# A change to a kernel

A Trainium2 kernel in Tile. Each change is traced through the code before it is run; then its result is given, and at the end why.

## The inputs

From the reference program:

~~~python
D_MODEL = 2048
BATCH = 1
SEQ = 256
DEPTH = 1
N_BRANCH = 4
BRANCH_W = 512
ML_HEADS = 4
ML_DQK = 64
ML_DV = 128
ML_CHUNK = 128
ML_CONV = 3
ATT_WINDOW = (128, 512, 2048)
ATT_DIL = (1, 4, 16)
ATT_NGROUP = 3
ATT_HEADS = 8
ATT_DH = 64
ATT_W = ATT_NGROUP * ATT_HEADS * ATT_DH
SG_CHUNK = 128
SG_GROUPS = 4
SG_DG = BRANCH_W // SG_GROUPS
POOL_WINDOWS = (2, 4, 8, 16)
POOL_DG = BRANCH_W // len(POOL_WINDOWS)
N_EGROUPS = 4
EXP_PER_GROUP = 8
N_EXPERTS = N_EGROUPS * EXP_PER_GROUP
TOP_K = 2
D_EXPERT = 512
MOE_BLOCK = 128
ALPHA = (2.0 * DEPTH) ** 0.25
BETA = (8.0 * DEPTH) ** -0.25
LN_EPS = 1e-5
NEG = -1e30
IN_SIZES = (ML_HEADS * ML_DQK, ML_HEADS * ML_DQK, ML_HEADS * ML_DV, ML_HEADS * ML_DV, 2 * 2 * ML_HEADS,
            ATT_W, ATT_W, ATT_W, BRANCH_W, BRANCH_W, BRANCH_W)
D_IN = sum(IN_SIZES)
IN_SPLITS = tuple(int(c) for c in np.cumsum(IN_SIZES)[:-1])
kernel_name = "hybrid_bidir_mlstm_dilattn_sgmlp_pool_hmoe"
_first_inputs = setup_inputs
~~~

The reference program's inputs, by name, type and shape:

~~~text
x: float32 [1, 256, 2048]
w_in: float32 [1, 2048, 7696]
ml_conv_w: float32 [1, 3, 512]
ml_gate_b: float32 [1, 2, 2, 4]
ml_norm_w: float32 [1, 512]
sg_ln_g: float32 [1, 512]
sg_ln_b: float32 [1, 512]
sg_w: float32 [1, 4, 128, 128]
sg_b: float32 [1, 4, 128]
pool_w: float32 [1, 4, 128, 128]
pool_scale: float32 [1, 512]
w_gate: float32 [1, 2048, 8192]
b_gate: float32 [1, 8192]
w_branch: float32 [1, 4, 512, 2048]
w_out: float32 [1, 2048, 2048]
ln1_g: float32 [1, 2048]
ln1_b: float32 [1, 2048]
w_router_group: float32 [1, 2048, 4]
b_router_group: float32 [1, 4]
w_router_expert: float32 [1, 2048, 32]
b_router_expert: float32 [1, 32]
w_exp_gate: float32 [1, 32, 2048, 512]
w_exp_up: float32 [1, 32, 2048, 512]
w_exp_down: float32 [1, 32, 512, 2048]
ln2_g: float32 [1, 2048]
ln2_b: float32 [1, 2048]
~~~

## The kernel

This version passes the check below. Parts that the changes do not touch are left out, as marked.

~~~python
from contextlib import ExitStack
import concourse.bass as bass
import concourse.tile as tile
from concourse import mybir
from concourse.bass import ds
from concourse.masks import make_identity
from concourse._compat import with_exitstack
F32 = mybir.dt.float32
F32R = mybir.dt.float32r
I32 = mybir.dt.int32
AF = mybir.ActivationFunctionType
OP = mybir.AluOpType
AX = mybir.AxisListType.X
PSUM = bass.MemoryType.PSUM
P = 128
T = 256
D = 2048
KT = D // P
NB = 4
NE = 32
CAP = 64
DE = 512
ALPHA = 2.0 ** 0.25
EPS = 1e-5
NEG = -1e30
# ... lines 26 to 31 stand in the diff
    V, S, G, PE = nc.vector, nc.scalar, nc.gpsimd, nc.tensor
# ... lines 33 to 41 stand in the diff
        return big.tile([P, 4096], dt, tag=tag, name=name)
    def sm(name):
# ... lines 44 to 49 stand in the diff
    G.memset(ones, 1.0)
    upper = glob.tile([P, P], F32, name="upper")
    G.memset(upper, 1.0)
    G.affine_select(upper, upper, pattern=[[1, P]], compare_op=OP.is_gt, fill=0.0, base=0, channel_multiplier=-1)
    rows = glob.tile([84, P], F32, name="rows")
    nc.sync.dma_start(rows[0:64], a["b_gate"].rearrange("(m p) -> m p", p=P))
    nc.sync.dma_start(rows[64:68], a["ml_norm_w"].rearrange("(m p) -> m p", p=P))
    nc.sync.dma_start(rows[68:72], a["pool_scale"].rearrange("(m p) -> m p", p=P))
    nc.sync.dma_start(rows[72:84], a["ml_conv_w"].rearrange("j (m p) -> (j m) p", p=P))
    cols = glob.tile([P, 84], F32, name="cols")
    pt = sm("pt_cols")
    PE.transpose(pt[:, :84], rows, ident[:84, :84])
    V.tensor_copy(cols, pt[:, :84])
    bgate = cols[:, 0:64]
    mlnw = cols[:, 64:68]
    plsc = cols[:, 68:72]
    convw = cols[:, 72:84]
    xh = big_tile("b1", F32R, "xh").rearrange("p (k t) -> p k t", k=KT)
    xl = big_tile("b2", F32R, "xl").rearrange("p (k t) -> p k t", k=KT)
# ... lines 69 to 75 stand in the diff
    def load_split(view, k0, c0, w):
        r = rawp.tile([P, KC, w], F32, tag="raw", name="wraw")
        nc.sync.dma_start(r, view[:, k0:k0 + KC, c0:c0 + w])
        h = splp.tile([P, KC, w], F32R, tag="hi", name="whi")
# ... lines 80 to 90 stand in the diff
                for k in range(KC):
                    kk = k0 + k
                    for i, (wt, x) in enumerate(((h, rh), (h, rl), (l, rh))):
                        PE.matmul(o, wt[:, k, b:b + P], x[:, kk, :],
                                  start=(kk == 0 and i == 0 and (m % 2 == 0)), stop=(kk == nk - 1 and i == 2),
                                  skip_group_check=True)
        return (ps, ps5) if ps5 is not None else ps
    def dense_N(view, nk, c0, rh, rl):
        ps = acc2("ps_n")
        for k0 in range(0, nk, KC):
            h, l = load_split(view, k0, c0, 512)
            for th in range(2):
                o = ps[:, th * 512:(th + 1) * 512]
                for k in range(KC):
                    kk = k0 + k
                    t = slice(th * P, (th + 1) * P)
                    for i, (x, wt) in enumerate(((rh, h), (rh, l), (rl, h))):
                        PE.matmul(o, x[:, kk, t], wt[:, k, :], start=(kk == 0 and i == 0),
                                  stop=(kk == nk - 1 and i == 2))
        return ps
    win = a["w_in"].rearrange("(p k) c -> p k c", p=P)
    wgv = a["w_gate"].rearrange("(p k) c -> p k c", p=P)
# ... lines 113 to 119 stand in the diff
        qk = m5[:, 1032:2056].rearrange("p (m t) -> p m t", m=4)
        vaug = m5[:, 2056:3088].rearrange("p (s h d) -> p s h d", s=2, h=4)
        so = m6[:, 0:1024].rearrange("p (m t) -> p m t", m=4)
# ... lines 123 to 129 stand in the diff
            V.tensor_scalar(qk[:, m], qkp[:, m, 0:256], convw[:, m:m + 1], None, op0=OP.mult)
            for j in (1, 2):
                V.scalar_tensor_tensor(qk[:, m], qkp[:, m, j:j + 256], convw[:, 4 * j + m:4 * j + m + 1], qk[:, m],
                                       op0=OP.mult, op1=OP.add)
        S.activation(m5[:, 1032:2056], m5[:, 1032:2056], AF.Silu)
        V.tensor_scalar(m5[:, 1032:1544], m5[:, 1032:1544], 0.125, None, op0=OP.mult)
        ps = dense_N(win, KT, MV, xh, xl)
        V.memset(vaug[:, :, :, 128:129], 1.0)
        for s in range(2):
            S.activation(vaug[:, s, :, 0:128], ps[:, s * 512:(s + 1) * 512].rearrange("p (h d) -> p h d", h=4), AF.Copy)
        ps, ps5 = dense_T(win, KT, MO, (0, 128, 256, 384, 400), xh, xl, w=528)
        S.activation(m6[:, 0:1024], ps, AF.Sigmoid)
        gs = mix.tile([P, T], F32, name="gs")
        V.tensor_copy(gs[96:128], ps5[96:128, :T])
        NR = 64
        rt = lambda n: mix.tile([NR, T], F32, tag=n, name=n)
        zi, zf = rt("zi"), rt("zf")
        gb = mix.tile([NR, 2], F32, name="gb")
        for t in (zi, zf, gb):
            G.memset(t, 0.0)
        for d in range(2):
            for j, z in enumerate((zi, zf)):
                nc.gpsimd.dma_start(z[32 * d:32 * d + 4], gs[112 + 8 * d + 4 * j:116 + 8 * d + 4 * j])
                nc.gpsimd.dma_start(gb[32 * d:32 * d + 4, j:j + 1], a["ml_gate_b"][d, j].rearrange("(h o) -> h o", o=1))
        V.tensor_scalar(zi, zi, gb[:, 0:1], None, op0=OP.add)
        V.tensor_scalar(zf, zf, gb[:, 1:2], None, op0=OP.add)
        e, w, y, den = rt("e"), rt("w"), rt("y"), rt("den")
        V.scalar_tensor_tensor(e, zf, -1.0, zf, op0=OP.mult, op1=OP.max)
        S.activation(e, e, AF.Exp, scale=-1.0)
        V.tensor_scalar(w, e, 1.0, None, op0=OP.add)
        S.activation(y, w, AF.Ln)
        V.tensor_scalar(w, w, 1.0, None, op0=OP.subtract)
        V.tensor_scalar(den, w, 0.0, None, op0=OP.is_equal)
        V.tensor_tensor(w, w, den, op=OP.add)
        V.tensor_tensor(y, y, den, op=OP.add)
        V.reciprocal(w, w)
        V.tensor_tensor(y, y, w, op=OP.mult)
        V.tensor_tensor(y, y, e, op=OP.mult)
        lf = den
        V.scalar_tensor_tensor(lf, zf, 0.0, y, op0=OP.min, op1=OP.subtract)
        fl2, zi2 = rt("fl2"), rt("zi2")
        for dst, src in ((fl2, lf), (zi2, zi)):
            V.tensor_copy(dst[0:32], src[0:32])
            V.tensor_copy(dst[32:64], src[32:64, ::-1])
        on = rt("on")
        G.memset(on, 1.0)
        bc = rt("w")
        V.tensor_tensor_scan(bc, on, fl2, 0.0, op0=OP.mult, op1=OP.add)
        aa = zi2
        V.tensor_tensor(aa, zi2, bc, op=OP.subtract)
        mm = rt("y")
        V.tensor_tensor_scan(mm, aa, aa, 0.0, op0=OP.max, op1=OP.max)
        flr = rt("e")
        V.tensor_tensor(flr, bc, mm, op=OP.add)
        S.activation(flr, flr, AF.Exp, scale=-1.0)
        arow, nmrow, frow = rt("zi"), rt("zf"), rt("den")
        for dst, src, sc in ((arow, aa, 1.0), (nmrow, mm, -1.0), (frow, flr, 1.0)):
            V.tensor_scalar(dst[0:32], src[0:32], sc, None, op0=OP.mult)
            V.tensor_scalar(dst[32:64], src[32:64, ::-1], sc, None, op0=OP.mult)
        acol = mix.tile([P, 2, NR], F32, name="acol")
        fcol = mix.tile([P, 2, NR], F32, name="fcol")
        for dst, src in ((acol, arow), (fcol, frow)):
            pt = sm("pt_rows")
            for s in range(2):
                PE.transpose(pt[:, s * NR:(s + 1) * NR], src[:, s * P:(s + 1) * P], ident[:NR, :NR])
            V.tensor_copy(dst.rearrange("p s r -> p (s r)"), pt[:, :2 * NR])
        stat = mix.tile([P, 8, 6], F32, name="stat")
        mv = mix.tile([P, 8, 2], F32, name="mv")
        for h in range(4):
            pr = slice(64 * (h % 2), 64 * (h % 2) + 64)
# ... lines 200 to 205 left out
            for d in range(2):
# ... lines 207 to 209 left out
                pT = {}
# ... lines 211 to 222 left out
                for t in range(2):
                    src = [s for s in range(2) if (s <= t if d == 0 else s >= t)]
# ... lines 225 to 242 left out
        epsc = glob.tile([P, 1], F32, name="epsc")
# ... lines 244 to 247 left out
        for h in range(4):
            pt = sm("pt_h")
# ... lines 250 to 255 left out
            V.scalar_tensor_tensor(yt, pt[:, :T], mlnw[:, h:h + 1], so[:, h], op0=OP.mult, op1=OP.mult)
            split(yh[:, 0, h], yl[:, 0, h], yt)
        u = m6[:, 2048:3072].rearrange("p (m t) -> p m t", m=4)
        ps = dense_T(win, KT, SU, (0, 128, 256, 384), xh, xl)
        S.activation(m6[:, 2048:3072], ps, AF.Gelu_apprx_tanh)
        sgw = mix.tile([P, 4, P], F32, name="sgw")
        nc.gpsimd.dma_start(sgw, a["sg_wT"])
        brow = mix.tile([1, 512], F32, name="brow")
        lng = mix.tile([P, 512], F32, name="lng")
        lnb = mix.tile([P, 512], F32, name="lnb")
        bsb = mix.tile([P, 512], F32, name="bsb")
        for dst, nm in ((lng, "sg_ln_g"), (lnb, "sg_ln_b"), (bsb, "sg_b")):
            r = mix.tile([1, 512], F32, tag="brow", name="brow")
            nc.gpsimd.dma_start(r, a[nm].rearrange("(o c) -> o c", o=1))
            G.partition_broadcast(dst, r)
        ps = dense_N(win, KT, SV, xh, xl)
        v = m6[:, 3072:4096].rearrange("p (s c) -> p s c", s=2)
        S.activation(m6[:, 3072:4096], ps, AF.Gelu_apprx_tanh)
        sstat = mix.tile([P, 2, 6], F32, name="sstat")
        smv = mix.tile([P, 2, 2], F32, name="smv")
        srs = mix.tile([P, 2], F32, name="srs")
        for c in range(2):
            V.bn_stats(sstat[:, c], v[:, c])
            V.bn_aggr(smv[:, c], sstat[:, c])
        S.activation(srs, smv[:, :, 1], AF.Sqrt, bias=epsc)
        V.reciprocal(srs, srs)
        for c in range(2):
            V.tensor_scalar(v[:, c], v[:, c], smv[:, c, 0:1], srs[:, c:c + 1], op0=OP.subtract, op1=OP.mult)
            V.tensor_tensor(v[:, c], v[:, c], lng, op=OP.mult)
            V.tensor_tensor(v[:, c], v[:, c], lnb, op=OP.add)
        for g in range(4):
            pm = sm("ps_mix")
            for c in range(2):
                PE.matmul(pm[:, c * P:(c + 1) * P], v[:, c, g * P:(g + 1) * P], sgw[:, g], start=True, stop=True)
            yt = mix.tile([P, T], F32, tag="yt", name="yt", bufs=2)
            for c in range(2):
                V.tensor_tensor(yt[:, c * P:(c + 1) * P], pm[:, c * P:(c + 1) * P], bsb[:, g * P:(g + 1) * P], op=OP.add)
            V.tensor_tensor(yt, yt, u[:, g], op=OP.mult)
            split(yh[:, 2, g], yl[:, 2, g], yt)
        pw = mix.tile([P, 4, P], F32, name="pw")
        nc.gpsimd.dma_start(pw, a["pool_w"].rearrange("g c d -> c g d"))
        ti = mix.tile([P, T], F32, name="ti")
        G.iota(ti, pattern=[[1, T]], base=0, channel_multiplier=0, allow_small_or_imprecise_dtypes=True)
        pp = mix.tile([P, 4, 272], F32, name="pp")
        G.memset(pp, 0.0)
        ps = dense_T(win, KT, PP, (0, 128, 256, 384), xh, xl)
        S.activation(pp[:, :, 8:264], ps.rearrange("p (m t) -> p m t", m=4), AF.Copy)
        for g in range(4):
            h = 1 << g
            cnt = mix.tile([P, T], F32, tag="cnt", name="cnt", bufs=2)
            ct = mix.tile([P, T], F32, tag="ct", name="ct", bufs=2)
            V.tensor_scalar(cnt, ti, float(h), float(T), op0=OP.add, op1=OP.min)
            V.tensor_scalar(ct, ti, float(h), 0.0, op0=OP.subtract, op1=OP.max)
            V.tensor_tensor(cnt, cnt, ct, op=OP.subtract)
            V.reciprocal(cnt, cnt)
            src, n = pp[:, g], 272
            w = 1
            while w < 2 * h:
                n -= w
                nx = mix.tile([P, 272], F32, tag="win", name="win", bufs=2)
                V.tensor_tensor(nx[:, :n], src[:, :n], src[:, w:w + n], op=OP.add)
                src, w = nx, 2 * w
            dd = mix.tile([P, T], F32, tag="dd", name="dd", bufs=2)
            V.tensor_tensor(dd, src[:, 8 - h:8 - h + T], cnt, op=OP.mult)
            V.tensor_tensor(dd, dd, pp[:, g, 8:264], op=OP.subtract)
            po = sm("ps_pool")
            PE.matmul(po[:, :T], pw[:, g], dd, start=True, stop=True)
# ... lines 323 to 329 stand in the diff
        jrow = att.tile([P, T], F32, name="jrow")
        G.iota(jrow.rearrange(perm_o, **pk), pattern=[[1, 4], [4, 4], [16, 16]], base=0, channel_multiplier=0,
               allow_small_or_imprecise_dtypes=True)
        nd = att.tile([P, 2, 512], F32, name="nd")
        pt = sm("pt_j")
        for s in range(2):
            PE.transpose(pt[:, s * P:(s + 1) * P], jrow[:, s * P:(s + 1) * P], ident)
# ... lines 337 to 354 stand in the diff
                                       op0=OP.mult, op1=OP.add)
        qa = big_tile("b5", F32, "qa").rearrange("p (m t) -> p m t", m=16)
        ka = big_tile("b6", F32, "ka").rearrange("p (m t) -> p m t", m=16)
        va = att.tile([P, 3, 2, 512], F32, name="va")
        for g in range(3):
            ps = dense_T(win, KT, AV + 512 * g, (0, 128, 256, 384), xh, xl)
            vT = att.tile([P, 4, T], F32, tag="vT", name="vT")
            for m in range(4):
                S.activation(vT[:, m].rearrange(perm_o, **pk), ps[:, m * T:(m + 1) * T].rearrange(perm_i, **pk), AF.Copy)
            for s in range(2):
                pt = sm("pt_v")
                for m in range(4):
                    PE.transpose(pt[:, m * P:(m + 1) * P], vT[:, m, s * P:(s + 1) * P], ident)
                S.activation(va[:, g, s], pt, AF.Copy)
            ps = dense_T(win, KT, AK + 512 * g, (0, 128, 256, 384), xh, xl)
            for m in range(4):
                V.tensor_copy(ka[:, 4 * g + m].rearrange(perm_o, **pk), ps[:, m * T:(m + 1) * T].rearrange(perm_i, **pk))
            ps = dense_T(win, KT, AQ + 512 * g, (0, 128, 256, 384), xh, xl)
            for m in range(4):
                S.activation(qa[:, 4 * g + m].rearrange(perm_o, **pk), ps[:, m * T:(m + 1) * T].rearrange(perm_i, **pk),
                             AF.Copy, scale=0.125)
        for hp in range(4):
            pso = sm("ps_o")
            for h in (2 * hp, 2 * hp + 1):
                pr = slice(64 * (h % 2), 64 * (h % 2) + 64)
                for s in range(2):
                    own = slice(s * P, (s + 1) * P)
                    pss = sm("ps_att")
                    for g, (o, n) in enumerate(((0, T), (T, P), (T + P, P))):
                        PE.matmul(pss[:, o:o + n], qa[pr, 4 * g + hp, own], ka[pr, 4 * g + hp, slice(0, T) if g == 0 else own],
                                  start=True, stop=True)
                    sc = att.tile([P, 512], F32, tag="sc", name="sc", bufs=2)
                    V.scalar_tensor_tensor(sc, nd[:, s], 2.0 ** (-(h + 1) / 3.0), pss, op0=OP.mult, op1=OP.add)
                    st = att.tile([P, 4], F32, tag="st", name="st", bufs=4)
                    V.tensor_reduce(st[:, 0:1], sc, axis=AX, op=OP.max, negate=True)
                    S.activation(sc, sc, AF.Exp, bias=st[:, 0:1], accum_out=st[:, 1:2])
                    V.reciprocal(st[:, 2:3], st[:, 1:2])
                    V.tensor_scalar(sc, sc, st[:, 2:3], None, op0=OP.mult)
                    ptp = sm("pt_p")
                    for b in range(4):
                        PE.transpose(ptp[:, b * P:(b + 1) * P], sc[:, b * P:(b + 1) * P], ident)
                    pT = att.tile([P, 512], F32, tag="pT", name="pT", bufs=2)
                    S.activation(pT, ptp, AF.Copy)
                    for b, (g, kt) in enumerate(((0, 0), (0, 1), (1, s), (2, s))):
                        PE.matmul(pso[pr, own], va[:, g, kt, 64 * h:64 * h + 64], pT[:, b * P:(b + 1) * P],
                                  start=(b == 0), stop=(b == 3))
            yt = att.tile([P, T], F32, tag="yta", name="yta", bufs=2)
            V.tensor_copy(yt.rearrange(perm_i, **pk), pso[:, :T].rearrange(perm_o, **pk))
            split(yh[:, 1, hp], yl[:, 1, hp], yt)
        mh = big_tile("b5", F32R, "mh").rearrange("p (k t) -> p k t", k=KT)
        ml = big_tile("b6", F32R, "ml").rearrange("p (k t) -> p k t", k=KT)
        for db in range(4):
            mer = att.tile([P, 4 * T], F32, tag="mer", name="mer", bufs=2)
            for i, n in enumerate((0, 2, 3, 1)):
                ps = dense_T(wgv, KT, n * D + 512 * db, (0, 128, 256, 384), xh, xl)
                sig = att.tile([P, 4 * T], F32, tag="sig", name="sig", bufs=2)
                for m in range(4):
                    e = n * 16 + db * 4 + m
                    S.activation(sig[:, m * T:(m + 1) * T], ps[:, m * T:(m + 1) * T], AF.Sigmoid, bias=bgate[:, e:e + 1])
                wb = a["w_branch"][n].rearrange("(k p) c -> p k c", p=P)
                ps = dense_T(wb, 4, 512 * db, (0, 128, 256, 384), yh[:, n], yl[:, n])
                if i == 0:
                    V.tensor_tensor(mer, sig, ps, op=OP.mult)
                else:
# ... lines 419 to 446 stand in the diff
            o = x1[:, s, 512 * c:512 * (c + 1)]
            V.scalar_tensor_tensor(o, xn[:, s, 512 * c:512 * (c + 1)], ALPHA, ps[:, 512 * s:512 * (s + 1)],
# ... lines 449 to 478 stand in the diff
    pt = sm("pt_lg")
    for s in range(2):
        PE.transpose(pt[:, s * 36:(s + 1) * 36], lgT[:, s * P:(s + 1) * P], ident[:36, :36])
    V.tensor_copy(lg.rearrange("p s c -> p (s c)"), pt[:, :72])
    i8 = rt.tile([P, 8], F32, name="i8")
    G.iota(i8, pattern=[[1, 8]], base=0, channel_multiplier=0, allow_small_or_imprecise_dtypes=True)
    r1 = lambda n: rt.tile([P, 2, 1], F32, name=n)
    def bc(t, n):
        return t.to_broadcast([P, 2, n])
    def first_max(src, n, nm):
        mx = r1("mx" + nm)
        V.tensor_reduce(mx, src, axis=AX, op=OP.max)
        eq = rt.tile([P, 2, n], F32, name="eq" + nm)
        V.tensor_tensor(eq, src, bc(mx, n), op=OP.is_equal)
        iv = i8[:, None, :n].to_broadcast([P, 2, n])
        V.scalar_tensor_tensor(eq, eq, -64.0, iv, op0=OP.mult, op1=OP.add)
        ix = r1("ix" + nm)
        V.tensor_reduce(ix, eq, axis=AX, op=OP.min)
        V.tensor_scalar(ix, ix, 64.0, None, op0=OP.add)
        oh = rt.tile([P, 2, n], F32, name="oh" + nm)
        V.tensor_tensor(oh, iv, bc(ix, n), op=OP.is_equal)
        return oh, mx
    goh, gmx = first_max(lg[:, :, 0:4], 4, "g")
    pe4 = rt.tile([P, 2, 4], F32, name="pe4")
    V.tensor_tensor(pe4, lg[:, :, 0:4], bc(gmx, 4), op=OP.subtract)
    S.activation(pe4, pe4, AF.Exp)
    psel = r1("psel")
    V.tensor_reduce(psel, pe4, axis=AX, op=OP.add)
    V.reciprocal(psel, psel)
    le4 = rt.tile([P, 2, 4, 8], F32, name="le4")
    for s in range(2):
        V.tensor_tensor(le4[:, s], lg[:, s, 4:36].rearrange("p (g e) -> p g e", g=4),
                        goh[:, s, :, None].to_broadcast([P, 4, 8]), op=OP.mult)
    le = rt.tile([P, 2, 8], F32, name="le")
    V.tensor_reduce(le, le4.rearrange("p s g e -> p s e g"), axis=AX, op=OP.add)
    oh1, mx1 = first_max(le, 8, "a")
    le2 = rt.tile([P, 2, 8], F32, name="le2")
    V.scalar_tensor_tensor(le2, oh1, NEG, le, op0=OP.mult, op1=OP.add)
    oh2, mx2 = first_max(le2, 8, "b")
    ex, w1s, w2s = r1("ex"), r1("w1s"), r1("w2s")
    V.tensor_tensor(ex, mx2, mx1, op=OP.subtract)
    S.activation(ex, ex, AF.Exp)
    V.tensor_scalar(w1s, ex, 1.0, None, op0=OP.add)
    V.reciprocal(w1s, w1s)
    V.tensor_tensor(w2s, ex, w1s, op=OP.mult)
    V.tensor_tensor(w1s, w1s, psel, op=OP.mult)
    V.tensor_tensor(w2s, w2s, psel, op=OP.mult)
    ohs = rt.tile([P, 2, 8], F32, name="ohs")
    V.tensor_tensor(ohs, oh1, oh2, op=OP.add)
    V.tensor_tensor(oh1, oh1, bc(w1s, 8), op=OP.mult)
    V.tensor_tensor(oh2, oh2, bc(w2s, 8), op=OP.mult)
    V.tensor_tensor(oh1, oh1, oh2, op=OP.add)
    asg = rt.tile([P, 2, NE], F32, name="asg")
    wts = rt.tile([P, 2, NE], F32, name="wts")
    for dst, src in ((asg, ohs), (wts, oh1)):
        for s in range(2):
            V.tensor_tensor(dst[:, s].rearrange("p (g e) -> p g e", g=4), goh[:, s, :, None].to_broadcast([P, 4, 8]),
                            src[:, s, None, :].to_broadcast([P, 4, 8]), op=OP.mult)
    pp_ = sm("ps_pos")
    PE.matmul(pp_[:, 0:32], upper, asg[:, 0], start=True, stop=True)
    PE.matmul(pp_[:, 32:64], ones, asg[:, 0], start=True, stop=False)
    PE.matmul(pp_[:, 32:64], upper, asg[:, 1], start=False, stop=True)
    PE.matmul(pp_[:, 64:96], ones, asg[:, 0], start=True, stop=False)
    PE.matmul(pp_[:, 64:96], ones, asg[:, 1], start=False, stop=True)
    pos = rt.tile([P, 2, NE], F32, name="pos")
    V.scalar_tensor_tensor(pos.rearrange("p s e -> p (s e)"), pp_[:, 0:64], 1.0, asg.rearrange("p s e -> p (s e)"),
                           op0=OP.add, op1=OP.mult)
    V.tensor_scalar(pos, pos, 1.0, None, op0=OP.subtract)
    cnt = rt.tile([1, NE + 1], I32, name="cnt")
    V.tensor_copy(cnt[:, 0:NE], pp_[0:1, 64:96])
# ... lines 549 to 628 stand in the diff
        V.tensor_copy(pcol[:, 1, :, None], wts[:, :, ds(e, 1)])
        oh = ex_p.tile([P, 2, CAP], F32, tag="oh", name="oh_l", bufs=2)
        ow = ex_p.tile([P, 2, CAP], F32, tag="ow", name="ow_l", bufs=2)
# ... lines 632 to 638 stand in the diff
                for s in range(2):
                    PE.matmul(pd[:, j * CAP:(j + 1) * CAP], x1k[:, s, k + j], oh[:, s], start=(s == 0), stop=(s == 1))
            V.tensor_copy(xe[:, k:k + 8].rearrange("p k c -> p (k c)"), pd)
        gu = acc2("gu_l")
        for wv, o0 in ((w1v, 0), (w3v, 512)):
            for k0 in range(0, KT, 2):
                wt = ring.tile([P, 1024], F32, tag="er", name="er_l")
                nc.sync.dma_start(wt, wv[ds(e, 1), :, k0 * DE:(k0 + 2) * DE].rearrange("e p f -> (e p) f"))
# ... lines 647 to 660 stand in the diff
            PE.transpose(pt[:CAP, s * P:(s + 1) * P], ow[:, s], ident)
        cb = ex_p.tile([P, 2 * P], F32, tag="cb", name="cb_l", bufs=2)
        V.tensor_copy(cb[:CAP], pt[:CAP, :2 * P])
        for hf in range(2):
            py = acc2("py_l")
            for k in range(4):
                wt = ring.tile([P, 1024], F32, tag="er", name="er_l")
                nc.sync.dma_start(wt, w2v[ds(e, 1), :, k, hf * 1024:(hf + 1) * 1024].rearrange("e p c -> (e p) c"))
# ... lines 669 to 675 stand in the diff
                    pc = sm("ps_cl")
# ... lines 677 to 694 stand in the diff
def _layout(inputs):
    import numpy as _np
    arr = {n: _np.asarray(inputs[n])[0] for n in _SAME}
    arr["sg_b"] = arr["sg_b"].reshape(-1)
    x = _np.asarray(inputs["x"])[0]
    arr["x"] = x
    arr["xT"] = x.T
    arr["sg_wT"] = _np.asarray(inputs["sg_w"])[0].transpose(2, 0, 1)
    return {n: _np.ascontiguousarray(v) for n, v in arr.items()}
def kernel(**inputs):
    import numpy as _np
    import concourse.bacc as _bacc
    import concourse.tile as _tile
    from concourse import mybir as _mybir
    from concourse.bass_utils import run_bass_kernel_spmd as _run
    nc = _bacc.Bacc("TRN2", target_bir_lowering=False, num_devices=1)
    arrays, args = {}, {}
    for name, v in _layout(inputs).items():
        arrays[f"in_{name}_dram"] = v
        args[name] = nc.dram_tensor(f"in_{name}_dram", v.shape, _mybir.dt.from_np(v.dtype), kind="ExternalInput").ap()
    out = nc.dram_tensor("out_0_dram", (T, D), F32, kind="ExternalOutput").ap()
# ... lines 716 to 718 left out
    return r.results[0]["out_0_dram"].reshape(1, T, D)
~~~

## The check

Each version is built for the chip and then run in the instruction-level simulator with its race detector on. The run must end, and the outputs must be finite and agree with the reference within bounds. A version can fail by a data race, a semaphore race, a deadlock, NaN or inf, wrong values, a read of memory that it has not written, or a refusal by the build. The simulator fills memory that was never written with NaN and refuses most reads of bytes that still belong to an earlier tile. Tile gives a tile its slot at its first write; tiles of one tag take their slots in the order in which the code first writes them, while other ready work may be reordered; a deadlock over slots is found when the kernel is built. The race detector takes semaphore waits and drains, with what follows from them, as order. Queue order serves between TensorE's matmuls and transposes, except in the row-tile case below; on another engine it does not order a compute instruction's write after an earlier compute instruction's read, whatever the distance. It also counts as data races, when nothing orders them, two engines on one PSUM bank and 32-partition quadrant, reads included; two matmuls from different row tiles of one tiling mode into one bank and quadrant; and two Pool instructions in which different Q7 cores both read or both write the same 16 partitions, the cores being counted from each operand's start partition. A wait on an engine's compute instruction covers its earlier compute instructions. Most reads of SBUF or PSUM bytes last written under another tensor's name are refused, padding included.

## Change 1, to the kernel above

~~~diff
--- before.py
+++ after.py
@@ -26,6 +26,7 @@
 MQ, MV, MO, AQ, AK, AV, SU, SV, PP = 0, 512, 1024, 1552, 3088, 4624, 6160, 6672, 7184
 KC = 2
 RAWN, SPLN = 8, 3
+RING, LATE = 30, 8
 @with_exitstack
 def kernel_body(ctx: ExitStack, tc: tile.TileContext, a, out):
     nc = tc.nc
@@ -33,9 +34,10 @@
     def pool(name, bufs=1, **kw):
         return ctx.enter_context(tc.tile_pool(name=name, bufs=bufs, **kw))
     glob = pool("glob")
-    rawp = pool("rawp", RAWN)
-    splp = pool("splp", SPLN)
-    big = pool("big")
+    dense = ctx.enter_context(ExitStack())
+    big = dense.enter_context(tc.tile_pool(name="big", bufs=1))
+    rawp = dense.enter_context(tc.tile_pool(name="rawp", bufs=RAWN))
+    splp = dense.enter_context(tc.tile_pool(name="splp", bufs=SPLN))
     pacc = pool("pacc", 2, space=PSUM)
     psm = pool("psm", 4, space=PSUM)
     def big_tile(tag, dt, name):
@@ -44,6 +46,9 @@
         return psm.tile([P, 512], F32, tag="sm", name=name)
     def acc2(name):
         return pacc.tile([P, 1024], F32, tag="acc", name=name)
+    wr = glob.tile([P, KT, 36], F32, name="wr")
+    nc.gpsimd.dma_start(wr[:, :, 0:4], a["w_router_group"].rearrange("(k p) c -> p k c", p=P))
+    nc.gpsimd.dma_start(wr[:, :, 4:36], a["w_router_expert"].rearrange("(k p) c -> p k c", p=P))
     ident = glob.tile([P, P], F32, name="ident")
     make_identity(nc, ident)
     ones = glob.tile([P, P], F32, name="ones")
@@ -69,7 +74,7 @@
     def split(hi, lo, src):
         S.activation(hi, src, AF.Copy)
         V.tensor_tensor(lo, src, hi.bitcast(F32), op=OP.subtract)
-    for c in range(4):
+    def load_x(c):
         r = rawp.tile([P, 4, T], F32, tag="raw", name="xraw")
         nc.sync.dma_start(r, a["xT"].rearrange("(p k) t -> p k t", p=P)[:, 4 * c:4 * c + 4])
         split(xh[:, 4 * c:4 * c + 4], xl[:, 4 * c:4 * c + 4], r)
@@ -80,11 +85,13 @@
         l = splp.tile([P, KC, w], F32R, tag="lo", name="wlo")
         split(h, l, r)
         return h, l
-    def dense_T(view, nk, c0, blocks, rh, rl, w=512):
+    def dense_T(view, nk, c0, blocks, rh, rl, w=512, first=False):
         tiles = []
         ps = acc2("ps_t")
         ps5 = sm("ps_t5") if len(blocks) > 4 else None
         for k0 in range(0, nk, KC):
+            if first and k0 % 4 == 0:
+                load_x(k0 // 4)
             h, l = load_split(view, k0, c0, w)
             for m, b in enumerate(blocks):
                 o = ps[:, m * T:(m + 1) * T] if m < 4 else ps5[:, :T]
@@ -113,7 +120,7 @@
     wov = a["w_out"].rearrange("(k p) c -> p k c", p=P)
     yh = big_tile("b3", F32R, "yh").rearrange("p (n k t) -> p n k t", n=NB, k=4)
     yl = big_tile("b4", F32R, "yl").rearrange("p (n k t) -> p n k t", n=NB, k=4)
-    with tc.tile_pool(name="mix", bufs=1) as mix:
+    with tc.tile_pool(name="mix", bufs=1, side="right") as mix:
         m5 = big_tile("b5", F32, "m5")
         m6 = big_tile("b6", F32, "m6")
         qkp = m5[:, 0:1032].rearrange("p (m t) -> p m t", m=4)
@@ -123,7 +130,7 @@
         hh = m6[:, 1024:2048].rearrange("p (s c) -> p s c", s=2)
         V.memset(qkp[:, :, 0:1], 0.0)
         V.memset(qkp[:, :, 257:258], 0.0)
-        ps = dense_T(win, KT, MQ, (0, 128, 256, 384), xh, xl)
+        ps = dense_T(win, KT, MQ, (0, 128, 256, 384), xh, xl, first=True)
         for m in range(4):
             S.activation(qkp[:, m, 1:257], ps[:, m * T:(m + 1) * T], AF.Copy)
         for m in range(4):
@@ -323,7 +330,7 @@
             yt = mix.tile([P, T], F32, tag="yt", name="yt", bufs=2)
             V.tensor_scalar(yt, po[:, :T], plsc[:, g:g + 1], None, op0=OP.mult)
             split(yh[:, 3, g], yl[:, 3, g], yt)
-    with tc.tile_pool(name="att", bufs=1, reuse_waits="tile") as att:
+    with tc.tile_pool(name="att", bufs=1, side="right", reuse_waits="tile") as att:
         perm_o = "p (c b a) -> p c b a"
         perm_i = "p (a b c) -> p c b a"
         pk = dict(c=4, b=4)
@@ -337,18 +344,18 @@
         icol = att.tile([P, 2], F32, name="icol")
         for s in range(2):
             V.tensor_copy(icol[:, s:s + 1], pt[:, s * P:s * P + 1])
-            dist = att.tile([P, T], F32, tag="dist", name="dist")
+            dist = att.tile([P, T], F32, tag="yta", name="dist", bufs=2)
             V.tensor_scalar(dist, jrow, icol[:, s:s + 1], None, op0=OP.subtract)
             V.scalar_tensor_tensor(dist, dist, -1.0, dist, op0=OP.mult, op1=OP.max)
             V.tensor_scalar(nd[:, s, 0:T], dist, 64.0, NEG, op0=OP.is_gt, op1=OP.mult)
             V.scalar_tensor_tensor(nd[:, s, 0:T], dist, -1.0, nd[:, s, 0:T], op0=OP.mult, op1=OP.add)
-            dint = att.tile([P, P], I32, tag="dint", name="dint")
+            dint = att.tile([P, P], I32, tag="pT", name="dint", bufs=2)
             V.tensor_copy(dint, dist[:, s * P:(s + 1) * P])
             for g, msk in ((1, 3), (2, 15)):
                 o = nd[:, s, T + P * (g - 1):T + P * g]
-                dm = att.tile([P, P], I32, tag="dm", name="dm")
+                dm = att.tile([P, P], I32, tag="pT", name="dm", bufs=2)
                 V.tensor_scalar(dm, dint, msk, None, op0=OP.bitwise_and)
-                dmf = att.tile([P, P], F32, tag="dmf", name="dmf")
+                dmf = att.tile([P, P], F32, tag="sc", name="dmf", bufs=2)
                 V.tensor_copy(dmf, dm)
                 V.tensor_scalar(o, dmf, 0.0, NEG, op0=OP.is_gt, op1=OP.mult)
                 V.scalar_tensor_tensor(o, dist[:, s * P:(s + 1) * P], -(2.0 ** (-8.0 * g / 3.0)), o,
@@ -419,28 +426,25 @@
                     V.tensor_tensor(sig, sig, ps, op=OP.mult)
                     V.tensor_tensor(mer, mer, sig, op=OP.add)
             split(mh[:, 4 * db:4 * db + 4], ml[:, 4 * db:4 * db + 4], mer.rearrange("p (k t) -> p k t", k=4))
+    x1p = pool("x1p", side="right", reuse_waits="tile")
+    x1 = x1p.tile([P, 2, D], F32, name="x1")
     xn = big_tile("b1", F32, "xn").rearrange("p (s c) -> p s c", s=2)
-    x1 = big_tile("b2", F32, "x1").rearrange("p (s c) -> p s c", s=2)
-    def ln_rows(nm, tag, stage):
-        dst = big_tile(tag, F32, nm)
-        r = big_tile(stage, F32, nm + "row")
-        for j, k in enumerate("gb"):
-            nc.gpsimd.dma_start(r[0:1, j * D:(j + 1) * D], a[nm + "_" + k].rearrange("(o c) -> o c", o=1))
-        G.partition_broadcast(dst, r[0:1])
-        return dst[:, 0:D], dst[:, D:2 * D]
-    g1, b1 = ln_rows("ln1", "b3", "b4")
+    gb = big_tile("b3", F32, "ln1gb")
+    gbr = big_tile("b4", F32, "ln1row")
+    for j, k in enumerate("gb"):
+        nc.gpsimd.dma_start(gbr[0:1, j * D:(j + 1) * D], a["ln1_" + k].rearrange("(o c) -> o c", o=1))
+    G.partition_broadcast(gb, gbr[0:1])
     for s in range(2):
         nc.gpsimd.dma_start(xn[:, s], a["x"][s * P:(s + 1) * P])
     stat = glob.tile([P, 2, 4, 6], F32, name="lstat")
-    def ln_apply(s, src, dst, g, b, nm):
+    def ln_stats(s):
         mv = glob.tile([P, 2], F32, tag="lmv", name="lmv", bufs=2)
-        rs = glob.tile([P, 1], F32, tag="lrs", name="lrs", bufs=2)
+        rs = glob.tile([P, 2], F32, tag="lrs", name="lrs", bufs=2)
         V.bn_aggr(mv, stat[:, s])
-        S.activation(rs, mv[:, 1:2], AF.Sqrt, bias=epsc)
-        V.reciprocal(rs, rs)
-        V.tensor_scalar(src, src, mv[:, 0:1], rs, op0=OP.subtract, op1=OP.mult)
-        V.tensor_tensor(src, src, g, op=OP.mult)
-        V.tensor_tensor(dst, src, b, op=OP.add)
+        S.activation(rs[:, 0:1], mv[:, 1:2], AF.Sqrt, bias=epsc)
+        V.reciprocal(rs[:, 0:1], rs[:, 0:1])
+        V.scalar_tensor_tensor(rs[:, 1:2], mv[:, 0:1], -1.0, rs[:, 0:1], op0=OP.mult, op1=OP.mult)
+        return mv, rs
     for c in range(4):
         ps = dense_N(wov, KT, 512 * c, mh, ml)
         for s in range(2):
@@ -449,30 +453,33 @@
                                    op0=OP.mult, op1=OP.add)
             V.bn_stats(stat[:, s, c], o)
     for s in range(2):
-        ln_apply(s, x1[:, s], x1[:, s], g1, b1, "1")
-    x1T = big_tile("b3", F32, "x1T").rearrange("p (k t) -> p k t", k=KT)
-    acc = big_tile("b4", F32, "acc").rearrange("p (s c) -> p s c", s=2)
-    G.tensor_scalar(acc.rearrange("p s c -> p (s c)"), x1.rearrange("p s c -> p (s c)"), ALPHA, None, op0=OP.mult)
+        mv, rs = ln_stats(s)
+        for c in range(4):
+            cc = slice(512 * c, 512 * (c + 1))
+            o = x1[:, s, cc]
+            S.activation(o, o, AF.Identity, bias=rs[:, 1:2], scale=rs[:, 0:1])
+            V.tensor_tensor(o, o, gb[:, cc], op=OP.mult)
+            (G if c % 2 else V).tensor_tensor(o, o, gb[:, D + 512 * c:D + 512 * (c + 1)], op=OP.add)
+    dense.close()
+    ring = pool("ring", RING, reuse_waits="tile")
+    ex_p = pool("ex", 1, reuse_waits="tile")
+    rt = pool("rt", 1, reuse_waits="tile")
+    acc = ex_p.tile([P, 2, D], F32, name="acc")
     x1k = x1.rearrange("p s (q k) -> p s k q", k=KT)
-    for k in range(0, KT, 2):
-        pt = sm("pt_x1")
-        for j in range(2):
-            for s in range(2):
-                PE.transpose(pt[:, (2 * j + s) * P:(2 * j + s + 1) * P], x1k[:, s, k + j], ident)
-        S.activation(x1T[:, k:k + 2].rearrange("p k t -> p (k t)"), pt, AF.Copy)
-    rt = pool("rt", 1)
-    wrs = rt.tile([P, KT * 36], F32, name="wrs")
-    nc.gpsimd.dma_start(wrs[:, 0:64], a["w_router_group"].rearrange("(p k) c -> p (k c)", p=P))
-    nc.gpsimd.dma_start(wrs[:, 64:576], a["w_router_expert"].rearrange("(p k) c -> p (k c)", p=P))
-    wr = rt.tile([P, KT, 36], F32, name="wr")
-    G.tensor_copy(wr[:, :, 0:4], wrs[:, 0:64].rearrange("p (k c) -> p k c", k=KT))
-    G.tensor_copy(wr[:, :, 4:36], wrs[:, 64:576].rearrange("p (k c) -> p k c", k=KT))
     rb = rt.tile([36, 1], F32, name="rb")
     nc.gpsimd.dma_start(rb[0:4], a["b_router_group"].rearrange("(c o) -> c o", o=1))
     nc.gpsimd.dma_start(rb[4:36], a["b_router_expert"].rearrange("(c o) -> c o", o=1))
     pl = sm("ps_lg")
-    for k in range(KT):
-        PE.matmul(pl[:36, :T], wr[:, k], x1T[:, k], start=(k == 0), stop=(k == KT - 1))
+    for s in range(2):
+        for k0 in range(0, KT, 4):
+            pt = sm("pt_x1")
+            for j in range(4):
+                PE.transpose(pt[:, j * P:(j + 1) * P], x1[:, s, (k0 + j) * P:(k0 + j + 1) * P], ident)
+            xt = rt.tile([P, 512], F32, tag="x1T", name="x1T", bufs=2)
+            S.activation(xt, pt, AF.Copy)
+            for j in range(4):
+                PE.matmul(pl[:36, s * P:(s + 1) * P], wr[:, k0 + j], xt[:, j * P:(j + 1) * P],
+                          start=(k0 + j == 0), stop=(k0 + j == KT - 1))
     lgT = rt.tile([36, T], F32, name="lgT")
     V.tensor_scalar(lgT, pl[:36, :T], rb, None, op0=OP.add)
     lg = rt.tile([P, 2, 36], F32, name="lg")
@@ -549,80 +556,13 @@
     V.tensor_reduce(cnt[:, NE:NE + 1], pp_[0:1, 64:96], axis=AX, op=OP.max)
     i64 = rt.tile([P, CAP], F32, name="i64")
     G.iota(i64, pattern=[[1, CAP]], base=0, channel_multiplier=0, allow_small_or_imprecise_dtypes=True)
-    g2, b2 = ln_rows("ln2", "b3", "b1")
-    ring = pool("ring", 5)
-    ex_p = pool("ex", 1)
-    nload = [0]
     def eload(src):
-        i = nload[0]
-        nload[0] += 1
-        if i % 2:
-            t = rawp.tile([P, 1024], F32, tag="raw", name="eraw")
-        else:
-            t = ring.tile([P, 1024], F32, tag="er", name="er")
+        t = ring.tile([P, 1024], F32, tag="er", name="er")
         nc.sync.dma_start(t, src)
         return t
     w1v = a["w_exp_gate"].rearrange("e (p k) f -> e p (k f)", p=P)
     w3v = a["w_exp_up"].rearrange("e (p k) f -> e p (k f)", p=P)
     w2v = a["w_exp_down"].rearrange("e (p k) c -> e p k c", p=P)
-    GE = 4
-    for g in range(NE // GE):
-        oh = ex_p.tile([P, 2, GE, CAP], F32, tag="oh", name="oh", bufs=2)
-        ow = ex_p.tile([P, 2, GE, CAP], F32, tag="ow", name="ow", bufs=2)
-        eg = slice(GE * g, GE * g + GE)
-        for s in range(2):
-            V.tensor_tensor(oh[:, s], i64[:, None, :].to_broadcast([P, GE, CAP]),
-                            pos[:, s, eg, None].to_broadcast([P, GE, CAP]), op=OP.is_equal)
-            V.tensor_tensor(ow[:, s], oh[:, s], wts[:, s, eg, None].to_broadcast([P, GE, CAP]), op=OP.mult)
-        xe = big_tile("b5" if g % 2 == 0 else "b6", F32, "xe").rearrange("p (k e c) -> p k e c", k=KT, e=GE)
-        for k in range(0, KT, 2):
-            pd = sm("ps_d")
-            for j in range(2):
-                for s in range(2):
-                    PE.matmul(pd[:, j * 256:(j + 1) * 256], x1k[:, s, k + j], oh[:, s].rearrange("p e c -> p (e c)"),
-                              start=(s == 0), stop=(s == 1))
-            (S.activation if k % 4 else lambda o, i, f: V.tensor_copy(o, i))(
-                xe[:, k:k + 2].rearrange("p k e c -> p (k e c)"), pd, AF.Copy)
-        for pr in range(GE // 2):
-            e0 = GE * g + 2 * pr
-            gu = acc2("gu")
-            for wv, o0 in ((w1v, 0), (w3v, 512)):
-                for k0 in range(0, KT, 2):
-                    wt = [eload(wv[e0 + j][:, k0 * DE:(k0 + 2) * DE]) for j in range(2)]
-                    for k in range(2):
-                        for j in range(2):
-                            PE.matmul(gu[64 * j:64 * j + 64, o0:o0 + 512], xe[:, k0 + k, 2 * pr + j],
-                                      wt[j][:, k * DE:(k + 1) * DE], start=(k0 + k == 0), stop=(k0 + k == KT - 1))
-            hs = ex_p.tile([P, DE], F32, tag="hs", name="hs", bufs=2)
-            S.activation(hs, gu[:, 0:512], AF.Silu)
-            V.tensor_tensor(hs, hs, gu[:, 512:1024], op=OP.mult)
-            hsk = hs.rearrange("p (f k) -> p k f", k=4)
-            pt = sm("pt_hs")
-            for k in range(4):
-                PE.transpose(pt[:, k * P:(k + 1) * P], hsk[:, k], ident)
-            hT = ex_p.tile([P, 4, P], F32, tag="hT", name="hT", bufs=2)
-            S.activation(hT.rearrange("p k c -> p (k c)"), pt, AF.Copy)
-            pt = sm("pt_ow")
-            for s in range(2):
-                PE.transpose(pt[:, s * P:(s + 1) * P], ow[:, s, 2 * pr:2 * pr + 2].rearrange("p e c -> p (e c)"), ident)
-            cb = ex_p.tile([P, 2 * P], F32, tag="cb", name="cb", bufs=2)
-            V.tensor_copy(cb, pt[:, :2 * P])
-            for hf in range(2):
-                py = acc2("py")
-                for k in range(4):
-                    wt = [eload(w2v[e0 + j][:, k, hf * 1024:(hf + 1) * 1024]) for j in range(2)]
-                    for c in range(2):
-                        for j in range(2):
-                            PE.matmul(py[64 * j:64 * j + 64, c * 512:(c + 1) * 512], hT[:, k, 64 * j:64 * j + 64],
-                                      wt[j][:, c * 512:(c + 1) * 512], start=(k == 0), stop=(k == 3))
-                ys = ex_p.tile([P, 1024], F32, tag="ys", name="ys", bufs=1)
-                S.activation(ys, py, AF.Copy)
-                for s in range(2):
-                    for c in range(2):
-                        pc = sm("ps_c")
-                        PE.matmul(pc, cb[:, s * P:(s + 1) * P], ys[:, c * 512:(c + 1) * 512], start=True, stop=True)
-                        o = acc[:, s, hf * 1024 + c * 512:hf * 1024 + (c + 1) * 512]
-                        V.tensor_tensor(o, o, pc, op=OP.add)
     def late_block(e, b):
         pcol = ex_p.tile([P, 2, 2], F32, tag="pcol", name="pcol")
         V.tensor_scalar(pcol[:, 0, :, None], pos[:, :, ds(e, 1)], float(b * CAP), None, op0=OP.subtract)
@@ -632,7 +572,7 @@
         for s in range(2):
             V.tensor_scalar(oh[:, s], i64, pcol[:, 0, s:s + 1], None, op0=OP.is_equal)
             V.tensor_scalar(ow[:, s], oh[:, s], pcol[:, 1, s:s + 1], None, op0=OP.mult)
-        xe = big_tile("b5", F32, "xe_l")[:, 0:KT * CAP].rearrange("p (k c) -> p k c", k=KT)
+        xe = ex_p.tile([P, KT, CAP], F32, tag="xe", name="xe_l", bufs=2)
         for k in range(0, KT, 8):
             pd = sm("ps_dl")
             for j in range(8):
@@ -647,14 +587,14 @@
                 for k in range(2):
                     PE.matmul(gu[:CAP, o0:o0 + 512], xe[:, k0 + k], wt[:, k * DE:(k + 1) * DE],
                               start=(k0 + k == 0), stop=(k0 + k == KT - 1))
-        hs = ex_p.tile([P, DE], F32, tag="hs", name="hs_l", bufs=2)
+        hs = ex_p.tile([P, DE], F32, tag="hs", name="hs_l")
         S.activation(hs[:CAP], gu[:CAP, 0:512], AF.Silu)
         V.tensor_tensor(hs[:CAP], hs[:CAP], gu[:CAP, 512:1024], op=OP.mult)
         hsk = hs[:CAP].rearrange("p (f k) -> p k f", k=4)
         pt = sm("pt_l")
         for k in range(4):
             PE.transpose(pt[:, k * CAP:(k + 1) * CAP], hsk[:, k], ident[:CAP, :CAP])
-        hT = ex_p.tile([P, 4, CAP], F32, tag="hT", name="hT_l", bufs=2)
+        hT = ex_p.tile([P, 4, CAP], F32, tag="hT", name="hT_l")
         V.tensor_copy(hT.rearrange("p k c -> p (k c)"), pt[:, :4 * CAP])
         pt = sm("pt_l2")
         for s in range(2):
@@ -669,7 +609,7 @@
                 for c in range(2):
                     PE.matmul(py[:CAP, c * 512:(c + 1) * 512], hT[:, k], wt[:, c * 512:(c + 1) * 512],
                               start=(k == 0), stop=(k == 3))
-            ys = ex_p.tile([P, 1024], F32, tag="ys", name="ys_l")
+            ys = ex_p.tile([P, 1024], F32, tag="ys", name="ys_l", bufs=2)
             V.tensor_copy(ys[:CAP], py[:CAP])
             for s in range(2):
                 for c in range(2):
@@ -677,18 +617,103 @@
                     PE.matmul(pc, cb[:CAP, s * P:(s + 1) * P], ys[:CAP, c * 512:(c + 1) * 512], start=True, stop=True)
                     o = acc[:, s, hf * 1024 + c * 512:hf * 1024 + (c + 1) * 512]
                     V.tensor_tensor(o, o, pc, op=OP.add)
-    most = nc.values_load(cnt[0:1, NE:NE + 1], min_val=0, max_val=T)
-    with tc.If(most > CAP):
-        with tc.For_i(0, NE) as e:
-            n = nc.values_load(cnt[0:1, ds(e, 1)], min_val=0, max_val=T)
-            for b in range(1, T // CAP):
-                with tc.If(n > b * CAP):
-                    late_block(e, b)
+    def dispatch(p):
+        oh = ex_p.tile([P, 2, 2, CAP], F32, tag="oh", name="oh", bufs=2)
+        ow = ex_p.tile([P, 2, 2, CAP], F32, tag="ow", name="ow", bufs=2)
+        eg = slice(2 * p, 2 * p + 2)
+        for s in range(2):
+            V.tensor_tensor(oh[:, s], i64[:, None, :].to_broadcast([P, 2, CAP]),
+                            pos[:, s, eg, None].to_broadcast([P, 2, CAP]), op=OP.is_equal)
+        xe = ex_p.tile([P, KT, 2, CAP], F32, tag="xe", name="xe", bufs=2)
+        for k in range(0, KT, 4):
+            pd = sm("ps_d")
+            for j in range(4):
+                for s in range(2):
+                    PE.matmul(pd[:, j * P:(j + 1) * P], x1k[:, s, k + j], oh[:, s].rearrange("p e c -> p (e c)"),
+                              start=(s == 0), stop=(s == 1))
+            (S.activation if k % 8 else lambda o, i, f: V.tensor_copy(o, i))(
+                xe[:, k:k + 4].rearrange("p k e c -> p (k e c)"), pd, AF.Copy)
+        for s in range(2):
+            V.tensor_tensor(ow[:, s], oh[:, s], wts[:, s, eg, None].to_broadcast([P, 2, CAP]), op=OP.mult)
+        return xe, ow
+    def gate_up(p, xe):
+        gu = acc2("gu")
+        for wv, o0 in ((w1v, 0), (w3v, 512)):
+            for k0 in range(0, KT, 2):
+                wt = [eload(wv[2 * p + j][:, k0 * DE:(k0 + 2) * DE]) for j in range(2)]
+                for k in range(2):
+                    for j in range(2):
+                        PE.matmul(gu[64 * j:64 * j + 64, o0:o0 + 512], xe[:, k0 + k, j],
+                                  wt[j][:, k * DE:(k + 1) * DE], start=(k0 + k == 0), stop=(k0 + k == KT - 1))
+        hs = ex_p.tile([P, DE], F32, tag="hs", name="hs")
+        S.activation(hs, gu[:, 0:512], AF.Silu)
+        V.tensor_tensor(hs, hs, gu[:, 512:1024], op=OP.mult)
+        return hs
+    def down(p, hs, ow, last):
+        hsk = hs.rearrange("p (f k) -> p k f", k=4)
+        pt = sm("pt_hs")
+        for k in range(4):
+            PE.transpose(pt[:, k * P:(k + 1) * P], hsk[:, k], ident)
+        hT = ex_p.tile([P, 4, P], F32, tag="hT", name="hT")
+        S.activation(hT.rearrange("p k c -> p (k c)"), pt, AF.Copy)
+        pt = sm("pt_ow")
+        for s in range(2):
+            PE.transpose(pt[:, s * P:(s + 1) * P], ow[:, s].rearrange("p e c -> p (e c)"), ident)
+        cb = ex_p.tile([P, 2 * P], F32, tag="cb", name="cb", bufs=2)
+        V.tensor_copy(cb, pt[:, :2 * P])
+        for hf in range(2):
+            py = acc2("py")
+            for k in range(4):
+                wt = [eload(w2v[2 * p + j][:, k, hf * 1024:(hf + 1) * 1024]) for j in range(2)]
+                for c in range(2):
+                    for j in range(2):
+                        PE.matmul(py[64 * j:64 * j + 64, c * 512:(c + 1) * 512], hT[:, k, 64 * j:64 * j + 64],
+                                  wt[j][:, c * 512:(c + 1) * 512], start=(k == 0), stop=(k == 3))
+            ys = ex_p.tile([P, 1024], F32, tag="ys", name="ys", bufs=2)
+            S.activation(ys[:, 0:512], py[:, 0:512], AF.Copy)
+            V.tensor_copy(ys[:, 512:1024], py[:, 512:1024])
+            for s in range(2):
+                for c in range(2):
+                    pc = sm("ps_c")
+                    PE.matmul(pc, cb[:, s * P:(s + 1) * P], ys[:, c * 512:(c + 1) * 512], start=True, stop=True)
+                    o = acc[:, s, hf * 1024 + c * 512:hf * 1024 + (c + 1) * 512]
+                    V.tensor_tensor(o, o, pc, op=OP.add)
+                    if last:
+                        V.bn_stats(stat[:, s, 2 * hf + c], o)
+    NP = NE // 2
+    nxt = dispatch(0)
+    G.tensor_scalar(acc.rearrange("p s c -> p (s c)"), x1.rearrange("p s c -> p (s c)"), ALPHA, None, op0=OP.mult)
+    for p in range(NP):
+        xe, ow = nxt
+        if p == LATE:
+            most = nc.values_load(cnt[0:1, NE:NE + 1], min_val=0, max_val=T)
+            with tc.If(most > CAP):
+                with tc.For_i(0, NE) as e:
+                    n = nc.values_load(cnt[0:1, ds(e, 1)], min_val=0, max_val=T)
+                    for b in range(1, T // CAP):
+                        with tc.If(n > b * CAP):
+                            late_block(e, b)
+        hs = gate_up(p, xe)
+        if p + 1 < NP:
+            nxt = dispatch(p + 1)
+        down(p, hs, ow, p == NP - 1)
+    gb2 = []
+    for nm in ("ln2_g", "ln2_b"):
+        t = ex_p.tile([P, D], F32, tag="xe", name=nm, bufs=2)
+        for c in range(2):
+            r = ring.tile([P, 1024], F32, tag="er", name="lnrow")
+            nc.gpsimd.dma_start(r[0:1], a[nm][c * 1024:(c + 1) * 1024].rearrange("(o c) -> o c", o=1))
+            G.partition_broadcast(t[:, c * 1024:(c + 1) * 1024], r[0:1])
+        gb2.append(t)
     for s in range(2):
+        mv, rs = ln_stats(s)
         for c in range(4):
-            V.bn_stats(stat[:, s, c], acc[:, s, 512 * c:512 * (c + 1)])
-        ln_apply(s, acc[:, s], acc[:, s], g2, b2, "2")
-        nc.sync.dma_start(out[s * P:(s + 1) * P], acc[:, s])
+            cc = slice(512 * c, 512 * (c + 1))
+            o = acc[:, s, cc]
+            V.scalar_tensor_tensor(o, o, mv[:, 0:1], gb2[0][:, cc], op0=OP.subtract, op1=OP.mult)
+            V.scalar_tensor_tensor(o, o, rs[:, 0:1], gb2[1][:, cc], op0=OP.mult, op1=OP.add)
+            if c % 2:
+                nc.sync.dma_start(out[s * P:(s + 1) * P, 512 * (c - 1):512 * (c + 1)], acc[:, s, 512 * (c - 1):512 * (c + 1)])
 _SAME = ["w_in", "ml_conv_w", "ml_gate_b", "ml_norm_w", "sg_ln_g", "sg_ln_b", "sg_b", "pool_w", "pool_scale", "w_gate",
          "b_gate", "w_branch", "w_out", "ln1_g", "ln1_b", "w_router_group", "b_router_group", "w_router_expert",
          "b_router_expert", "w_exp_gate", "w_exp_up", "w_exp_down", "ln2_g", "ln2_b"]
~~~

### Trace

1. Hunks in order.
   - Constants `RING, LATE = 30, 8` are added.
   - `big`, `rawp` and `splp` move into an inner `ExitStack` named `dense`, with `big` first.
   - `wr` moves to `glob` with layout "(k p) c", loaded by two Pool-queue DMAs.
   - The x load becomes `load_x(c)`, called from `dense_T(..., first=True)`.
   - `mix` and `att` go to `side="right"`. The temporaries `dist`, `dint`, `dm`, `dmf` move to tags yta, pT, pT and sc.
   - `x1` goes to pool `x1p` on the right. `ln_rows` and `ln_apply` go; `ln_stats` and inline LN1 replace them.
   - `dense.close()` is followed by `ring`(30), `ex`, `rt`. `acc` moves to `ex`, and router transposes go through tag x1T.
   - Late tiles change tags and bufs: xe, hs, hT, ys.
   - Expert work becomes `dispatch`, `gate_up`, `down`, pipelined by one pair. The late `If` sits at p == 8.
   - LN2 uses tag xe for gamma and beta, ring for rows, and stores half rows.

2. Pool nesting. The left stack is glob, big, rawp, splp, and `dense.close()` leaves in the order splp, rawp, big. Of the pools still open, only `x1p` (right side) and PSUM pools were entered later, so nothing sits above splp on the left. After the close, is any closed pool still used? `xn`, `gb`, `mh`, `ml` are last read in the projection and LN1 loops above the close, and `gbr` in the `G.partition_broadcast` before them. `eload` uses `ring`, late `xe` uses `ex_p`. No later `big_tile` or `rawp` call remains.

3. Space in the attention phase, in bytes. big 6*16384 = 98304. rawp 8*4224 = 33792, the maximum being `[P,2,528]`. splp 3*2*4224 = 25344. Sum 157440. att: jrow 1024, nd 4096, icol 32, va 12288, vT 4096, sc 4096, st 128, pT 4096, yta 2048, mer 8192, sig 8192, giving 48288. glob: wr 2304, ident, ones, upper and rows 2048, cols 352, lstat 192, epsc 32, lmv and lrs 128, giving 5056. Total 210784 against about 208 KiB, which fits by about 2000. Against the earlier version att loses 1024 + 3*512 = 2560 and glob gains 2304, so this phase shrinks by 256 whatever the unseen lines put in glob.

4. mix phase: it grows by `wr` only, 2304. The printed mix tiles come to about 39 KiB beside 157440 + 5056, near 198 KiB, but lines 200 to 255 are left out and the total cannot be formed.

5. Expert phase: ring 30*4096 = 122880. ex: acc 16384, oh 2048, ow 2048, xe 16384, hs 2048, hT 2048, cb 2048, ys 8192, pcol 32, giving 51232. x1 is 16384, rt near 7800, glob 5056. The sum is about 203350, more than 9 KiB below the limit of about 208 KiB.

6. `load_x`. k0 = 0 loads K tiles 0..3; k0 = 2 loads none and reads 2, 3; k0 = 4 loads 4..7; k0 = 12 loads 12..15; k0 = 14 reads 14, 15. Each xh/xl slice is written in program order before its first matmul, and this is the first `dense_T`. Later calls find all 16 tiles.

7. att temporaries. For s = 0, dint takes one pT slot and dm (g=1) the other; dm (g=2) needs the latter again, freed by `V.tensor_copy(dmf, dm)`. dint frees after the second mask. For s = 1, dint then finds a slot. dist has two yta slots and dmf two sc slots, with bufs=2 on every use of these tags. Each reader takes only the 512 or 1024 bytes its own tile wrote, so no stale bytes of another name are read.

8. LN1. `rs[:, 1:2]` = (mean * -1) * rstd, and Identity computes x*rstd - mean*rstd; gamma and beta follow from `gb[:, cc]` and `gb[:, D + 512*c...]`. `gb` holds both, D each, from `gbr[0:1]`, where row 0 is fully written. GpSimd's odd-c adds touch SBUF only, all starting at partition 0, so the same core owns the same partitions each time. The Trainium skill's formula func(scale*in + bias) with [128,1] pointers covers the operands.

9. Router. Transposed column block `(k0+j)*P` puts feature k*128+p on partition p, and `wr` "(k p) c -> p k c" matches. `pl[:36, 0:128]` completes its 16 matmuls before the s = 1 group starts; that start clears bits of the same bank, not the data, as the Trainium skill says in its PSUM page. pl holds one of four psm slots while pt_x1 cycles through the others; pl's first write follows the first pt_x1, so no cycle arises.

10. dispatch. x1k uses feature q*16+k, matching `w1v` "(p k) f". Each `pd[:, j*P:(j+1)*P]` pair (s = 0, 1) finishes before the next j starts. k = 0 and 8 go to Vector, 4 and 12 to Scalar; 4*2*64 = 512 columns fill xe[:, k:k+4].

11. Slots, first trip: xe(0), ow(0); gate_up(0); xe(1), ow(1) in the second slots; down(0) frees ow(0). Trip 7: dispatch(8) takes the slot freed by gate_up(6), and gate_up(7) frees xe(7). At p = 8, xe(8) and ow(8) are live across the `If`. Does `late_block` then starve? It needs one xe, one oh and one ow slot: xe(7)'s, and ow(7)'s after down(7), are free, and oh(8) ended at the ow multiply. The blocks b = 1..3 use them one after another. hs and hT with one buffer free after down(7)'s transposes and matmuls. At p = 15 no dispatch follows; `ln2_g` takes xe(14)'s slot and `ln2_b` waits for xe(15), read by the already issued gate_up(15).

12. pcol is first written inside the conditional, over bytes of closed pools. Its wait on old tenants is Tile's dependency; by p = 8 Vector has consumed long chains that follow every tile of those pools. No printed line leaves that access unordered.

13. PSUM. gu halves lie in separate banks, and j = 0/1 outputs in different quadrant pairs; all contractions are 128 deep there, so no two row tiles arise. The late path contracts 64 rows only in its hsk transposes and its combine matmuls, unchanged. ys splits py: Scalar bank 0, Vector bank 1, so no collision.

14. acc is set by `G.tensor_scalar(acc..., ALPHA)` before p = 0, hence before any add or the late block. On p = 15 `bn_stats` for index 2*hf+c follows the last add to that column block, and late additions happened at p = 8. All four blocks per s are written before `ln_stats(s)`. LN2: (acc - mean)*g, then *rstd + b. Each store covers blocks c-1 and c after both are finished.

15. LN rows: `r[0:1]` is written by DMA and read by the broadcast only there; t's two 1024 halves fill all of D. The ring slot is awaited like any er tile.

16. No fault is found. The riskiest access is the ring's first weight loads over bytes of big/raw tiles, for instance `gb` still read in LN1; it is closed by Tile's tracked reuse (`reuse_waits="tile"`) with all dense readers issued before `dense.close()`. Remaining doubt lies in that reuse mechanism and the left-out mix lines. The forecast is a pass.

Verdict before the run: it passes the check (chance of passing: 80 in 100).

### Result

The version deadlocked.

~~~text
DeadlockException: Deadlock detected!
Tile ow_l_12810 (needed by I-12778, BassTileConditionalBlock from kernel.py::690) is waiting for a slot of tag 'ow' of pool 'ex' (bufs=2); only 1 of that tag's slots is held (by ow_12610), but this control-flow block can't start until as many are free as its body uses.
If the tiles on a line above must be live at the same time, raise bufs= for their tag or give some of them another tag.
  line 741, in kernel: with _tile.TileContext(nc) as tc:
~~~

## Trying a fix

The message says that `ow_l_12810` needs a slot of tag 'ow' (bufs=2) before the conditional block may start, while `ow_12610` holds one. The loop over `b` writes three `ow_l` tiles one after another, so the body likely reserves both slots; step 11 counted one as enough. At p == LATE, `ow` of pair 8 is already written by `dispatch`, but `down(8)` reads it only after the `If`. Neither can go first. The change's early dispatch and mid-loop `If` made this cycle. Tag 'xe' has it too: `xe` of pair 8 waits for `gate_up(8)`, while `xe_l` shares its two slots. The block's `xe_l` and `ow_l` must not need slots held across it. Separate one-buffer tags keep the early dispatch; `pcol` already serves the same three blocks with one buffer.

~~~diff
--- before.py
+++ after.py
@@ -569,9 +569,9 @@
         V.tensor_copy(pcol[:, 1, :, None], wts[:, :, ds(e, 1)])
         oh = ex_p.tile([P, 2, CAP], F32, tag="oh", name="oh_l", bufs=2)
-        ow = ex_p.tile([P, 2, CAP], F32, tag="ow", name="ow_l", bufs=2)
+        ow = ex_p.tile([P, 2, CAP], F32, tag="owl", name="ow_l")
         for s in range(2):
             V.tensor_scalar(oh[:, s], i64, pcol[:, 0, s:s + 1], None, op0=OP.is_equal)
             V.tensor_scalar(ow[:, s], oh[:, s], pcol[:, 1, s:s + 1], None, op0=OP.mult)
-        xe = ex_p.tile([P, KT, CAP], F32, tag="xe", name="xe_l", bufs=2)
+        xe = ex_p.tile([P, KT, CAP], F32, tag="xel", name="xe_l")
         for k in range(0, KT, 8):
             pd = sm("ps_dl")
~~~

No tile of the two new tags lives outside the block, and the other shared tags, oh, hs, hT, cb, ys, er and the PSUM tags, have no tile live across it. The cost is 512 + 4096 = 4608 bytes per partition, bringing the estimate near 207960 of about 208 KiB. The remaining risk is a fault that the build-time deadlock hid, above all in the reuse of dense bytes or in values; a pass is likelier. Chance of passing: 80 in 100.

The patched version passed the check.

The pass confirms that the deadlock came from slots shared across the conditional. The patch cures the fault for the check and keeps both the early dispatch and the `If` at p == 8, though it was not run on a chip. It gives up 4608 bytes per partition and the second buffer of `xe_l` and `ow_l`. Neither hunk was run alone, so the need for the `xe_l` hunk is not proven. Another place to mend is the `If` itself, moved below the loop with the `bn_stats` taken again after it.

## Why change 1 failed

The rule that decides is the message's: the block "can't start until as many are free as its body uses". Its body traces `late_block` three times, and with one `ow` slot held and one free, the need must be two. Before the change the same `If` stood after the whole expert loop, where no `ow` or `xe` tile still had a reader to come.

On a chip. The build stops while the instructions are being ordered, so no program exists and nothing reaches a chip.

The trace in hindsight. Step 11 went wrong. It saw that "xe(8) and ow(8) are live across the `If`", but answered that `late_block` "needs one xe, one oh and one ow slot" and that b = 1..3 use them "one after another". That assumed that slots are handed out call by call inside the block. Tile schedules everything in an `If` as a discrete unit, so its slots have to be free at its start.

The printed code had the counts: three traced calls, `bufs=2` on `ow` and `xe`, and one slot of each carried over by `xe, ow = nxt`. Step 16 then named the ring's weight loads as the riskiest access, away from the slots. The room for the repair could be read from step 5, which put the expert phase more than 9 KiB below the limit; the patched version, with two more tags, passed.

To carry over. When a Tile control-flow block stands between the write and a later read of some tile, as it does when a conditional is moved into a software-pipelined loop, list the tiles written before the block and read after it, and compare the slots left in each tag with the slots that the block's body uses, counting every call traced inside it, up to the tag's `bufs`.
